# A change to a kernel

A Trainium2 kernel in raw Bass. Each change is traced through the code before it is run; then its result is given, and at the end why.

## The inputs

From the reference program:

~~~python
D_MODEL = 1024
BATCH = 1
SEQ = 512
DEPTH = 2
RG_WIDTH = D_MODEL // 2
RG_BLOCKS = 8
RG_BLOCK = RG_WIDTH // RG_BLOCKS
CONV_WIDTH = 4
RG_C = 8.0
GLA_HEADS = 4
GLA_VDIM = D_MODEL // 2
GLA_KDIM = GLA_VDIM // 2
GLA_HK = GLA_KDIM // GLA_HEADS
GLA_HV = GLA_VDIM // GLA_HEADS
GLA_LOWRANK = 16
GLA_GATE_TAU = 16.0
GLA_CHUNK = 64
EVEN_IN = 2 * RG_WIDTH + 2 * GLA_KDIM + 2 * GLA_VDIM + GLA_LOWRANK
MIX_WIDTH = RG_WIDTH + GLA_VDIM
FOX_HEADS = 16
FOX_HD = D_MODEL // FOX_HEADS
FOX_BLOCK = 128
ODD_IN = 4 * D_MODEL + FOX_HEADS
D_FF = 4 * D_MODEL
N_EVEN = (DEPTH + 1) // 2
N_ODD = DEPTH // 2
ALPHA = (2 * DEPTH) ** 0.25
BETA = (8 * DEPTH) ** -0.25
LN_EPS = 1e-5
RMS_EPS = 1e-6
HEAD_DIM = 64
ATTN_SCALE = HEAD_DIM ** -0.5
ROPE_THETA = 10000.0
Q_BLOCK = 128
NEG_INF = -1e30
NORM_EPS = 1e-6
A_HEADS = D_MODEL // (4 * HEAD_DIM)
A_KV_HEADS = max(1, A_HEADS // 2)
A_WINDOW = 128
B_HEADS = D_MODEL // (4 * HEAD_DIM)
B_KV_HEADS = 1
CMP_STRIDE = 16
SLC_LEN = 64
def setup_inputs(seed=0):
    out = dict(first_inputs(seed))
    for name, value in second_inputs(seed + 1).items():
        if name != "x":
            out[name + "_2"] = value
    return out
def setup_inputs(seed=0):
    import zlib
    import numpy as np
    out = dict(_drawn_inputs(seed))
    spreads = {}
    factors = {'ev_conv_b': 3.51,
     'ev_rg_ba': 54.325,
     'ev_rg_bx': 37.568,
     'ev_gla_w_up': 3.088,
     'ev_gla_b_up': 8.0,
     'ev_gla_norm_g': 6.621,
     'od_b_f': 37.488,
     'od_q_norm_g': 8.0,
     'od_k_norm_g': 8.0,
     'mlp_b1': 3.945,
     'mlp_b2': 2.772,
     'ada_b_2': 3.769,
     'attn_sinks_2': 8.0,
     'cmp_k_w1_2': 4.316,
     'cmp_k_w2_2': 4.387,
     'cmp_pe_k_2': 8.0,
     'cmp_pe_v_2': 8.0,
     'gdn_norm_2': 2.7}
    for name, (base, spread) in spreads.items():
        noise = np.random.default_rng([zlib.crc32(name.encode()), seed]).standard_normal(out[name].shape)
        drawn = base * np.exp(spread * noise) if base else spread * noise
        out[name] = jnp.asarray(drawn.astype(out[name].dtype))
    for name, factor in factors.items():
        out[name] = (out[name] * factor).astype(out[name].dtype)
    return out
~~~

## The kernel

This version passes the check below. Parts that the changes do not touch are left out, as marked.

~~~python
import collections
import numpy as np
import concourse.bass as bass
from concourse import mybir
from concourse.alu_op_type import AluOpType as ALU
P = 128
D = 1024
T = 512
KT = D // P
NTB = T // P
RING = 4
NSPLIT = 3
# ... lines 13 to 17 left out
NEG = -1e30
# ... lines 19 to 33 left out
class Columns:
    def __init__(self, items):
        self.at, self.n = {}, 0
        for name, width in items:
# ... lines 38 to 45 stand in the diff
                ("fox_bf", 1), ("fox_qg", 1), ("fox_kg", 1), ("mlp_b1", 64), ("mlp_b2", 16), ("c2", 8),
                ("final", 8)])
VEC2 = Columns([("norm_mix", 8), ("norm_ffn", 8), ("conv_w", 48), ("gdn_norm", 1), ("sinks", 4),
                ("A_log", 4), ("dt_bias", 4), ("pe_k", 16), ("pe_v", 16)])
def constants():
    out = np.zeros((P, CONST.n), np.float32)
    def put(name, a, rows=P):
        c, w = CONST.at[name]
        out[:rows, c:c + w] = np.asarray(a, np.float32).reshape(rows, w)
    r, c = np.arange(P)[:, None], np.arange(P)[None, :]
    same = r // 64 == c // 64
    put("ident", r == c)
    put("ones", np.ones((P, P)))
    put("mean", np.full((P, P), 1.0 / D))
    put("one64", same)
    put("mean64", same / 64.0)
    put("tri", same & (r <= c))
    rot = np.zeros((P, P))
    for h in (0, 64):
        for d in range(32):
            rot[h + 32 + d, h + d] = -1.0
            rot[h + d, h + 32 + d] = 1.0
# ... lines 68 to 76 stand in the diff
    put("chunk_reset", np.broadcast_to(t % 64 != 0, (P, T)))
    inv = (1.0 / (10000.0 ** (np.arange(0, 64, 2, dtype=np.float32) / 64))).astype(np.float32)
    ang = (t.astype(np.float32)[None, :] * inv[:, None]).astype(np.float32)
    put("cos", np.tile(np.cos(ang), (4, 1)))
    put("sin", np.tile(np.sin(ang), (4, 1)))
    ends = np.arange(N_CMP) * 16 + 31
    valid = ends[None, None, :] <= (np.arange(NTB)[None, :, None] * P + np.arange(P)[:, None, None])
    put("cmp_add", np.where(valid, 0.0, NEG))
# ... lines 85 to 87 left out
def causal_rows():
    out = np.zeros((P, T), np.float32)
    out[:, T - P:] = np.where(np.arange(P)[None, :] <= np.arange(P)[:, None], 0.0, NEG)
# ... lines 91 to 100 left out
def panels_of(w):
    k, n = w.shape
    pk, pn = -k % D, -n % P
# ... lines 104 to 117 left out
    def put(w, *keys):
        panels = panels_of(np.asarray(w))
        per = len(panels) // len(keys)
        assert per * len(keys) == len(panels), keys
        for n, key in enumerate(keys):
            data[key] = list(panels[n * per:(n + 1) * per])
# ... lines 124 to 131 left out
        for half in range(2):
# ... lines 133 to 156 left out
    for half in range(2):
# ... lines 158 to 189 left out
    two = lambda g: np.concatenate([g, g])[:, None]
# ... lines 191 to 216 left out
        for half in range(2):
# ... lines 218 to 246 left out
class Ledger:
# ... lines 248 to 254 left out
    def step(self, name, by=1):
        sem = self.sem(name)
        self.value[name] += by
        return sem, by
    def mark(self, name, *event, by=1):
        sem = self.sem(name)
        self.value[name] += by
        self.also(name, *event)
        return sem, by
    def also(self, name, *event):
        assert event not in self.made, event
        self.made[event] = (name, self.value[name])
    def last(self, name):
        return self.sem(name), self.value[name]
    def at(self, *event):
        if not self.table:
            return self.sem("unknown"), 1
        name, value = self.table[event]
        return self.sem(name), value
def build(nc, io, table):
    ev = Ledger(nc, table)
    at, mark, step, last = ev.at, ev.mark, ev.step, ev.last
# ... lines 277 to 287 left out
    U = sb("work", [P, KT, T])
    UHI = sb_alias("in_high", nc.sbuf_base, [P, KT, T], F32R)
    ULO = sb("in_low", [P, KT, T], F32R)
    U2 = sb_alias("work_2", nc.sbuf_base, [P, KT, T], F32)
    M = sb("mixer_out", [P, KT, T])
    H = sb("hidden", [P, 32, T])
# ... lines 294 to 305 left out
    COL = sb("columns", [P, 256])
# ... lines 307 to 309 left out
    def const(name, rows=P):
        c, w = CONST.at[name]
        return C[0:rows, c:c + w]
# ... lines 313 to 318 left out
    ident, ones = const("ident"), const("ones")
    EPS = {1e-5: const("eps")[:, 0:1], 1e-6: const("eps")[:, 1:2]}
    R = TMP[:, 0, 0:T]
    LNG, LNS, RB = (COL[:, 88 + 8 * z:96 + 8 * z] for z in range(3))
# ... lines 323 to 329 stand in the diff
    u_split = lambda k: (UHI[:, k, :], ULO[:, k, :])
    h_split = lambda k: (HSPLIT[:, 0, k, :], HSPLIT[:, 1, k, :])
    STAGE = 16
# ... lines 333 to 335 left out
    split_panels = [n for n, key in enumerate(KEYS) if key[0] not in WHOLE]
    split_turn = {n: i for i, n in enumerate(split_panels)}
    ada_panels = {key[1]: n for n, key in enumerate(KEYS) if key[0] == "ada"}
# ... lines 339 to 367 left out
    tok = wide(AV, 3).rearrange("p (b c) -> p b c", b=NTB)
# ... lines 369 to 371 left out
    ngc, brow, crow = gc, gl, lnq
    c4 = lambda ap: ap.rearrange("p (b h) -> p b h", b=NTB)
    xw = lambda ap: ap.rearrange("p (j n) -> p j n", j=16)
    hid = PT[:, 1, 0:4 * 32].rearrange("p (w m n) -> p w m n", w=2, m=2)
# ... lines 376 to 382 stand in the diff
    glast = COL[:, 32:64]
    ulo = lambda n: U2[:, n, :]
    gw = lambda e, n: ulo(n) if e == 0 else U[:, n, :]
    ga = lambda h: (B[0], B[6])[h % 2]
    gb_ = lambda h: (B[1], B[7])[h % 2]
    def split_tile(l, ahead_, h):
        z = (hyb_turn(l) + ahead_) % NSPLIT
# ... lines 390 to 396 stand in the diff
    v_new = (heads(5), heads(7))
    decay = glast.rearrange("p (h c) -> p h c", h=GH)
    def fox_items():
        items = []
        for hp in range(KT):
            q, k_ = (fox_tile(hp, z) for z in (0, 1))
            for b in reversed(range(NTB)):
                w_ = (b + 1) * P
                for e in range(2):
                    hr = slice(64 * e, 64 * e + 64)
# ... lines 407 to 410 left out
    def hyb_items():
        items = []
        add, mul, c0 = const("cmp_add"), const("cmp_mul"), CONST.at["band"][0]
        for hp in range(2):
            for b in range(NTB):
# ... lines 416 to 424 left out
        for hp in range(2):
            for b in range(NTB):
# ... lines 427 to 429 left out
                causal = const("chunk_reset")[:, T - w_:T]
                halves = [(slice(64 * e, 64 * e + 64), B[5][64 * e:64 * e + 64, b * P:w_]) for e in range(2)]
                for hr, out in halves:
                    items.append(dict(q=H[hr, BQ + hp, b * P:w_], k=kcmp[hr, :], width=N_CMP, gates=gates(0), out=out,
                                      mask=add[:, cols], valid=mul[:, cols], v=[vcmp], start=True, stop=False))
                for hr, out in halves:
                    items.append(dict(q=H[hr, BQR + hp, b * P:w_], k=H[hr, KS2, 0:w_], width=w_, gates=gates(1), out=out,
                                      mask=causal, v=[vsw[:, c, 0:64] for c in range(b + 1)], start=False, stop=False))
                for hr, out in halves:
                    items.append(dict(q=H[hr, BQR + hp, b * P:w_], k=H[hr, KW2, 0:w_], width=w_, gates=gates(2), out=out,
                                      mask=causal, v=[vsw[:, c, 64:128] for c in range(b + 1)], start=False, stop=True))
# ... lines 441 to 443 left out
    def delta_steps():
        out = []
        for pair in range(2):
            hs = (2 * pair, 2 * pair + 1)
# ... lines 448 to 454 stand in the diff
    HYB_SLOTS, FOX_SLOTS = 34, 34
    STEPS = {(1 + n // 2, n % 2): what for n, what in enumerate(delta_steps())}
    assert len(STEPS) <= 2 * (HYB_SLOTS - 1)
# ... lines 458 to 463 left out
    def tensor_program():
# ... lines 465 to 474 left out
        def gemm(key, x, ktiles=KT, ready=None):
            bank = gemm_bank(key)
# ... lines 477 to 545 left out
        def even():
# ... lines 547 to 579 left out
            for m in range(2):
                pe.wait_ge(*at("gla_ke", m))
                if m == 0:
                    pe.wait_ge(*at("v_out", NTB - 1))
# ... lines 584 to 632 left out
        def paired_attention(name, items, probs, turn_banks, slots, begin, fill, out_free):
            n = len(items) // 2
            for d in range(slots):
# ... lines 636 to 656 left out
                for z in range(2):
                    if z:
                        fill(d, 1)
                    if 1 <= d <= n:
                        i = 2 * d - 2 + z
                        w, bank = items[i]["width"], turn_banks[i % len(turn_banks)]
# ... lines 663 to 669 left out
        def fox():
            gemm(("fl",), u_split, ready=lambda k: ("norm_out", "ln", 1, k))
            gemm_tok(("fv", 0), 4, 2, 512, ("fv", 0), B[4:8])
            def norm(hp, z):
                bank = gemm_bank(("fnorm", hp, z))
# ... lines 675 to 695 left out
            def out_free(d):
                if d % 4 == 0:
                    if d == 0:
                        pe.wait_ge(*at("fv_out", 1, NTB - 1))
# ... lines 700 to 702 left out
        def hybrid(l):
# ... lines 704 to 746 left out
            pe.wait_ge(*at("tok_out", l, NTB - 1))
# ... lines 748 to 823 left out
            paired_attention(("hyb", l), hyb_items(), HYB_PROBS, [B[4]], HYB_SLOTS, begin, fill, out_free)
        def delta_step(l, name, *which):
            if name == "rows":
                h, = which
# ... lines 828 to 841 stand in the diff
                ins.then_inc(*mark("tensor_gdn", "gdn_tok", l, h))
            elif name == "kk":
                h, = which
# ... lines 845 to 895 stand in the diff
                pe.wait_ge(*at("scan_state", l, c))
                if c == 0:
                    pe.wait_ge(*at("gdn_uw", l, 3))
                for h in range(GH):
                    ins = pe.matmul(B[0][o:o + 64, h * P:h * P + P], wt(l, h)[:, ck], ST2[:, h, :], start=True, stop=True)
# ... lines 901 to 903 left out
                for h in range(GH):
                    pe.matmul(bo[:, h * 64:h * 64 + 64], ST2[:, h, :], H[:, h, ck], start=(h == 0), stop=False,
                              skip_group_check=True)
            elif name == "kv":
                c, = which
                b, o, ck, VN, bo = c // 2, 64 * (c % 2), chunk(c), v_new[c % 2], B[6 + c % 2]
                pe.wait_ge(*at("scan_vnew", l, c))
                if c < 7:
                    for h in range(GH):
                        ins = pe.matmul(B[1][:, h * P:h * P + P], H[o:o + 64, KDEC + h, blk(b)], VN[o:o + 64, h, :],
# ... lines 914 to 920 stand in the diff
        even()
        project(lambda m: ("even_out", m), 0, lambda k: ("even_low", k))
        layer_norm(0)
# ... lines 924 to 933 left out
    def vector_program():
        prepared = 0
        def low(n):
            z = split_turn[n] % NSPLIT
            v.wait_ge(*at("high", n))
            v.tensor_tensor(WLO[:, z, :], ring[:, n % RING, :], WHI[:, z, :].bitcast(F32),
                            ALU.subtract).then_inc(*mark("weights_low", "low", n))
# ... lines 941 to 956 left out
        def softplus_neg(sem, out, x, tmp, event):
# ... lines 958 to 960 left out
            v.tensor_tensor(out, tmp, out, ALU.subtract).then_inc(*mark(sem, "softplus_neg", event))
            v.wait_ge(*last(sem))
        def conv4(sem, src, tile, wcol, bias, event):
            v.tensor_scalar(tile, src[:, 0:T], wcol(0), bias, ALU.mult,
                            ALU.add if bias is not None else ALU.bypass).then_inc(*step(sem))
# ... lines 966 to 969 left out
        def partial_sum(sem, total, tiles, m, event):
            if 1 <= m <= KT - 3:
                if ev.value.get(sem):
                    v.wait_ge(*last(sem))
                v.tensor_tensor(total, tiles(0) if m == 1 else total, tiles(m), ALU.add).then_inc(
# ... lines 975 to 979 left out
        def residual(key, i, m, event):
            prepare(ahead(key))
            v.wait_ge(*at("evicted", key))
            v.scalar_tensor_tensor(X[:, m, :], X[:, m, :], ALPHA, TMP[:, m % 2, 0:T], ALU.mult,
                                   ALU.add).then_inc(*mark("residual", *event))
        def gated(key, m, gcol_, event):
            prepare(ahead(key))
            v.wait_ge(*at("gemm", key))
            v.scalar_tensor_tensor(X[:, m, :], B_of(key)[:, :], gcol_[:, m:m + 1], X[:, m, :], ALU.mult,
                                   ALU.add).then_inc(*mark("residual", "evicted", key))
            ev.also("residual", *event)
        def layer_norm(i, gcol_, bcol, mod):
            v.wait_ge(*at("ln_mean", i, KT - 1))
            for k in range(KT):
                v.wait_ge(*at("res", i, k))
                v.tensor_tensor(X[:, k, :], X[:, k, :], B[2][:, :], ALU.subtract).then_inc(
                    *mark("vector_norm", "ln_centre", i, k))
            if mod is not None:
# ... lines 998 to 1001 left out
                v.tensor_tensor(LNS, LNS, mod[:, 0:8], ALU.add).then_inc(*mark("modulations", "ln_shift", i))
# ... lines 1003 to 1010 left out
        def norm_split(event, gain, shift):
            def tile_low(k):
                v.wait_ge(*at("norm_high", *event, k))
                v.scalar_tensor_tensor(ULO[:, k, :], H[:, STAGE + k, :], shift(k), UHI[:, k, :].bitcast(F32), ALU.add,
                                       ALU.subtract).then_inc(*mark("vector_norm", "norm_out", *event, k))
# ... lines 1016 to 1024 left out
        def input_low(k, src, high, event):
            v.wait_ge(*at(*high))
            v.tensor_tensor(ULO[:, k, :], src, UHI[:, k, :].bitcast(F32), ALU.subtract).then_inc(
                *mark("vector_norm", *event))
        def hidden_low(at_, tmp, high, event):
            v.wait_ge(*at(*high))
            v.tensor_tensor(HSPLIT[:, 1, at_, :], tmp, HSPLIT[:, 0, at_, :].bitcast(F32), ALU.subtract).then_inc(
                *mark("vector_mlp", *event))
        def mlp(l, i, mod):
            for half in range(2):
                for j in range(HALF):
# ... lines 1036 to 1039 left out
                    v.tensor_tensor(h, h, h, ALU.mult).then_inc(*mark("vector_mlp", "up_square", l, half, j))
                    hidden_low(j, h, ("up_high", l, half, j), ("up_low", l, half, j))
                if half == 0:
# ... lines 1043 to 1047 left out
                    v.tensor_tensor(gb, gb, RB, ALU.add).then_inc(*mark("modulations", "mlp_gate", l))
# ... lines 1049 to 1097 left out
                v.tensor_tensor_scan(bc, const("chunk_reset"), la, 0.0, ALU.mult, ALU.add).then_inc(
                    *mark(sem, "gla_cum", m))
# ... lines 1100 to 1158 left out
        def paired_attention(name, items, probs, turn_banks, slots, bias, fill, end):
            n, sem = len(items) // 2, "vector_attention"
            for d in range(slots):
# ... lines 1162 to 1195 left out
                if 1 <= d <= n:
                    i = 2 * d - 1
                    w, bank = items[i]["width"], turn_banks[i % len(turn_banks)]
# ... lines 1199 to 1228 left out
                v.tensor_tensor(part, part, const("causal"), ALU.add).then_inc(*step("vector_attention"))
# ... lines 1230 to 1250 left out
        def hybrid(l):
# ... lines 1252 to 1260 left out
            def rope(key, dst):
# ... lines 1262 to 1265 left out
                v.tensor_tensor(TMP[:, 1, 0:T], B[2][:, :], const("sin"), ALU.mult).then_inc(*mark(sem, "rope_sin", key))
                v.tensor_tensor(dst, rope_raw(key), const("cos"), ALU.mult).then_inc(*step(sem))
                v.wait_ge(*last(sem))
                v.tensor_tensor(dst, dst, TMP[:, 1, 0:T], ALU.add).then_inc(*mark(sem, "rope", key))
# ... lines 1270 to 1276 left out
            def windows(which, src, pos):
                x, base = H[:, XK + which, 0:16 * N_CMP], M[:, src, :]
                v.wait_ge(*at("evicted", (("kc", "vc")[which], l)))
                for jp in range(16):
                    v.tensor_scalar(x[:, jp * N_CMP:(jp + 1) * N_CMP], base[:, 2 * jp:2 * jp + 16 * (N_CMP - 1) + 1:16],
                                    vec2(pos, jp, jp + 1), None, ALU.add).then_inc(
# ... lines 1283 to 1299 left out
            for b in range(NTB):
                v.tensor_tensor(x[:, b, :], sm[:, b, 12:16], vec2("dt_bias"), ALU.add).then_inc(*step(sem))
# ... lines 1302 to 1305 left out
            for b in range(NTB):
                v.scalar_tensor_tensor(x[:, b, :], c4(gc)[:, b, :], -1.0, COL[:, 84:88], ALU.mult, ALU.mult).then_inc(
                    *(mark(sem, "gcol", l) if b == NTB - 1 else step(sem)))
# ... lines 1309 to 1329 left out
            if l == 0:
                v.wait_ge(*at("causal"))
# ... lines 1332 to 1375 left out
        def delta_columns(l, part):
            sem = "vector_gdn"
            if part == 0:
                v.wait_ge(*at("l2_ln", l))
                v.wait_ge(*at("decay_sums", l))
                v.scalar_tensor_tensor(bege, lnk, -0.5, gc, ALU.mult, ALU.add).then_inc(*step(sem))
                v.tensor_tensor(COL[:, 64:80], lnq, lnk, ALU.subtract).then_inc(*step(sem))
                v.wait_ge(*last(sem))
                v.scalar_tensor_tensor(crow, lnq, -0.5, gc, ALU.mult, ALU.add).then_inc(*step(sem))
                v.wait_ge(*last(sem))
                v.scalar_tensor_tensor(ngc, lnk, -0.5, gc, ALU.mult, ALU.subtract).then_inc(*step(sem))
                v.wait_ge(*last(sem))
                v.tensor_tensor(gle, gl, ngc, ALU.add).then_inc(*mark(sem, "gdn_exponents", l))
            else:
                v.wait_ge(*at("gdn_exp", l))
                v.tensor_tensor(bege, bege, beta, ALU.mult).then_inc(*step(sem))
                v.tensor_tensor(brow, brow, beta, ALU.mult).then_inc(*mark(sem, "gdn_cols", l))
# ... lines 1393 to 1440 stand in the diff
            elif name == "q":
# ... lines 1442 to 1457 stand in the diff
                c, = which
                b, o, VN = c // 2, 64 * (c % 2), v_new[c % 2]
                v.wait_ge(*at("scan_w", l, c))
                v.tensor_tensor(VN[o:o + 64, :, :], H[o:o + 64, UT:UT + GH, blk(b)],
                                B[0][o:o + 64, :].rearrange("p (h e) -> p h e", h=GH), ALU.subtract).then_inc(
                                    *mark(sem, "scan_vnew", l, c))
                if c < 7:
                    v.tensor_tensor(state[(c + 1) % 2], state[c % 2], decay[:, :, c:c + 1].broadcast_to([P, GH, P]),
# ... lines 1466 to 1468 left out
            elif name == "kv":
                c, = which
                if c < 7:
                    after_c = state[(c + 1) % 2]
                    v.wait_ge(*at("scan_kv", l, c))
                    v.tensor_tensor(after_c, after_c, B[1][:, :].rearrange("p (h e) -> p h e", h=GH), ALU.add).then_inc(
# ... lines 1475 to 1479 left out
        v.tensor_scalar(scales, scales, 1.0, None, ALU.add).then_inc(*step("modulations"))
        scales = V1[:, c0 + 96:c0 + 192].rearrange("p (s x) -> p s x", x=24)[:, :, 8:16]
        v.tensor_scalar(scales, scales, 1.0, None, ALU.add).then_inc(*step("modulations"))
        v.wait_ge(*last("modulations"))
        for n in range(4):
            for k in (2 * n, 2 * n + 1):
# ... lines 1486 to 1488 left out
                v.tensor_scalar(H[:, STAGE + k, :], X[:, k, :], MODS[:, 8 + k:9 + k], MODS[:, k:k + 1], ALU.mult,
                                ALU.add).then_inc(*mark("vector_start", "u_stage", k))
# ... lines 1491 to 1511 left out
    def scalar_program():
        prepared = 0
        def high(n):
# ... lines 1515 to 1518 left out
            s.activation(WHI[:, i % NSPLIT, :], ring[:, n % RING, :], ACT.Copy).then_inc(*mark("weights_high", "high", n))
# ... lines 1520 to 1530 left out
        def evict_blocks(gemm_event, last_panel, banks, dst, width, event):
            prepare(ahead(last_panel))
            s.wait_ge(*at(*gemm_event))
            for b in range(NTB):
                s.activation(dst(b), banks[b][:, 0:width], ACT.Copy).then_inc(*mark("scalar_evict", *event, b))
        def input_high(k, src, ready, event):
            s.wait_ge(*at(*ready))
            s.activation(UHI[:, k, :], src, ACT.Copy).then_inc(*mark("scalar_norm", *event))
# ... lines 1539 to 1541 left out
        def softplus(sem, x, tmp, event):
            s.activation(tmp, x, ACT.Abs).then_inc(*step(sem))
            s.wait_ge(*last(sem))
            s.activation(tmp, tmp, ACT.Exp, scale=-1.0).then_inc(*step(sem))
            s.wait_ge(*last(sem))
            s.activation(tmp, tmp, ACT.Ln, bias=1.0).then_inc(*mark(sem, "softplus", event))
        def inv_sqrt(sem, bank, eps, out, event, scale=1.0, key=None):
            s.activation(out, bank[:, :], ACT.Ln, bias=EPS[eps], scale=scale).then_inc(
                *(step(sem) if key is None else mark(sem, "evicted", key)))
            s.wait_ge(*last(sem))
            s.activation(out, out, ACT.Exp, scale=-0.5).then_inc(*mark(sem, *event))
        def residual(key, m, gcol_, bias, before):
# ... lines 1554 to 1558 left out
            if bias is None:
                s.activation(tmp, B_of(key)[:, :], ACT.Copy, scale=gcol_[:, m:m + 1]).then_inc(
# ... lines 1561 to 1697 left out
        def paired_attention(name, items, probs, turn_banks, slots, fill, end):
            n, sem = len(items) // 2, "scalar_attention"
            for d in range(slots):
# ... lines 1701 to 1712 left out
                if 1 <= d <= n:
                    i = 2 * d - 2
                    w, bank = items[i]["width"], turn_banks[i % len(turn_banks)]
# ... lines 1716 to 1772 left out
        def hybrid(l):
# ... lines 1774 to 1794 left out
                s.activation(H[:, m, :], H[:, m, :], ACT.Silu).then_inc(*mark(sem, "conv_done", l, m))
# ... lines 1796 to 1821 left out
            for name, dst in (("kc", KC), ("vc", VC)):
# ... lines 1823 to 1825 left out
                s.activation(M[0:64, dst, :], B_of(key)[0:64, :], ACT.Copy).then_inc(*step("scalar_evict"))
                s.wait_ge(*at("cmp_edge", name, l))
                s.activation(M[64:P, dst, 0:T - 1], B_of(key)[64:P, 1:T], ACT.Copy).then_inc(
# ... lines 1829 to 1831 left out
            s.wait_ge(*at("tok_out", l, NTB - 1))
            for src, dst, event in ((sm[:, :, 16:20], c4(beta), "hyb_gates"), (sm[:, :, 0:12], sm[:, :, 32:44], "nsa_gates")):
                s.activation(dst, src, ACT.Exp, scale=-1.0).then_inc(*step(sem))
# ... lines 1835 to 1837 left out
                s.activation(dst, dst, ACT.Exp, scale=-1.0).then_inc(*mark(sem, event, l))
            s.wait_ge(*at("gcol_neg", l))
            softplus(sem, gcol, gl, ("gcol", l))
            s.activation(COL[:, 84:88], vec2("A_log"), ACT.Exp).then_inc(*mark(sem, "a_exp", l))
# ... lines 1842 to 1874 left out
            s.activation(H[0:64, CMP, 0:N_CMP], B[2][0:64, 0:N_CMP], ACT.Copy).then_inc(*step(sem))
            s.activation(H[64:P, CMP, 0:N_CMP], B[4][64:P, 0:N_CMP], ACT.Copy).then_inc(*step(sem))
            s.activation(vcmp, B[3][0:N_CMP, 0:64], ACT.Copy).then_inc(*mark(sem, "cmp_done", l))
# ... lines 1878 to 1881 left out
            s.activation(lnq, B[6][:, 0:16], ACT.Ln, bias=const("eps")[:, 2:3], scale=float(P)).then_inc(*step(sem))
# ... lines 1883 to 1920 left out
        def attention_and_delta(l):
            def fill(d, part):
                if (d, part) == (0, 0):
                    s.wait_ge(*at("gdn_exponents", l))
                    s.activation(glast, B[7][:, 32:64], ACT.Exp).then_inc(*step("scalar_gdn"))
                    s.activation(brow, COL[:, 64:80], ACT.Exp, scale=0.5).then_inc(*step("scalar_gdn"))
                    s.activation(gle, gle, ACT.Exp).then_inc(*step("scalar_gdn"))
                    s.activation(bege, bege, ACT.Exp).then_inc(*mark("scalar_gdn", "gdn_exp", l))
                if (d, part) in STEPS:
                    delta_step(l, *STEPS[d, part])
            def end(d):
                if d in HYB_ENDS:
                    t = HYB_ENDS[d]
                    s.wait_ge(*at("hyb", l, "product", d))
                    s.activation(M[:, t, :], B[5][:, :], ACT.Copy).then_inc(*mark("scalar_hybrid", "hyb_mix", l, t))
            paired_attention(("hyb", l), hyb_items(), HYB_PROBS, [B[4]], HYB_SLOTS, fill, end)
        def delta_step(l, name, *which):
            sem = "scalar_gdn"
# ... lines 1939 to 1947 stand in the diff
                s.wait_ge(*at("gdn_tok", l, h))
                for dst, bank, scale in ((gw(e, VBT), gb_(h), beta), (H[:, KDEC + h, :], ga(h), gle)):
                    if scale is gle:
                        s.wait_ge(*at("gdn_kbg", l, h))
                    for b in range(NTB):
# ... lines 1953 to 1971 stand in the diff
                    input_high(c - 1, M[:, c - 1, :], ("hyb_mix", l, c - 1), ("hyb_high", l, c - 1))
            elif name == "kv":
                c, = which
                s.wait_ge(*at("scan_o", l, c))
                s.activation(M[:, 4:8, chunk(c)], B[6 + c % 2][:, 0:256].rearrange("p (h t) -> p h t", h=GH),
                             ACT.Copy).then_inc(*mark(sem, "scan_out", l, c))
# ... lines 1978 to 2018 left out
    def gpsimd_program():
# ... lines 2020 to 2022 left out
        for hd in range(FOX_H):
            if hd >= 4:
                g.wait_ge(*at("fox", "max", 8 * ((hd - 4) // 2) + 6 + hd % 2))
            g.dma_start(fox_bias(hd), io["forget"][hd:hd + 1, :].broadcast_to([P, T])).then_inc(
# ... lines 2027 to 2078 left out
~~~

## The check

Each version is built for the chip and then run in the instruction-level simulator with its race detector on. The run must end, and the outputs must be finite and agree with the reference within bounds. A version can fail by a data race, a semaphore race, a deadlock, NaN or inf, wrong values, a read of memory that it has not written, or a refusal by the build. The simulator fills memory that was never written with NaN and refuses most reads of bytes that still belong to an earlier tile. The race detector takes semaphore waits and drains, with what follows from them, as order. Queue order serves between TensorE's matmuls and transposes, except in the row-tile case below; on another engine it does not order a compute instruction's write after an earlier compute instruction's read, whatever the distance. It also counts as data races, when nothing orders them, two engines on one PSUM bank and 32-partition quadrant, reads included; two matmuls from different row tiles of one tiling mode into one bank and quadrant; and two Pool instructions in which different Q7 cores both read or both write the same 16 partitions, the cores being counted from each operand's start partition. A wait on an engine's compute instruction covers its earlier compute instructions. Most reads of SBUF or PSUM bytes last written under another tensor's name are refused, padding included.

## Change 1, to the kernel above

~~~diff
--- before.py
+++ after.py
@@ -38,8 +38,8 @@
             self.at[name] = (self.n, width)
             self.n += width
 CONST = Columns([("ident", 128), ("ones", 128), ("mean", 128), ("one64", 128), ("mean64", 128), ("tri", 128),
-                 ("rot", 128), ("band", 128), ("causal", 128), ("decay_mask", 128), ("strict", 128),
-                 ("levels", 6 * 128), ("gla_mask", 64), ("chunk_reset", T), ("cos", T), ("sin", T),
+                 ("rot", 128), ("band", 128), ("causal", 128), ("decay_mask", 64), ("ident64", 64),
+                 ("levels", 6 * 64), ("gla_mask", 64), ("chunk_reset", T), ("cos", T), ("sin", T),
                  ("cmp_add", NTB * N_CMP), ("cmp_mul", NTB * N_CMP), ("eps", 3)])
 VEC1 = Columns([("c", 8), ("ada_b", N_ADA), ("ln_g", 32), ("ln_b", 32), ("conv_w", 16), ("conv_b", 4),
                 ("rg_ba", 4), ("rg_bx", 4), ("rg_lam", 4), ("gla_b", 2), ("gla_g", 4), ("gla_up", 256),
@@ -68,9 +68,10 @@
     put("rot", rot)
     put("causal", np.where(c <= r, 0.0, NEG))
     put("band", np.where(c > r, 0.0, NEG))
-    put("decay_mask", np.where(same & (r <= c), 0.0, NEG))
-    put("strict", same & (r < c))
-    put("levels", np.stack([((c >> k) & 1 == 1) & ((r >> k) & 1 == 0) & (r >> (k + 1) == c >> (k + 1))
+    i, j = np.arange(P)[:, None] % 64, np.arange(64)[None, :]
+    put("decay_mask", np.where(i <= j, 0.0, NEG))
+    put("ident64", i == j)
+    put("levels", np.stack([((j >> k) & 1 == 1) & ((i >> k) & 1 == 0) & (i >> (k + 1) == j >> (k + 1))
                             for k in range(6)], 1))
     put("gla_mask", np.tile(np.triu(np.ones((64, 64))), (2, 1)))
     t = np.arange(T)
@@ -323,7 +324,9 @@
     blk = lambda b: slice(b * P, b * P + P)
     chunk = lambda c: slice(c * 64, c * 64 + 64)
     r4 = lambda ap: ap.rearrange("p (b c) -> p b c", b=NTB)
-    over = lambda ap: ap.rearrange("p (a c) -> p a c", a=1).broadcast_to([P, NTB, P])
+    over = lambda ap: ap.rearrange("p (a c) -> p a c", a=1).broadcast_to([P, 2 * NTB, 64])
+    r8 = lambda ap: ap.rearrange("p (n c) -> p n c", n=2 * NTB)
+    half = lambda z: slice(64 * z, 64 * z + 64)
     wide = lambda a, n=4: H[:, a:a + n, :].rearrange("p a t -> p (a t)")
     u = lambda k: U[:, k, :]
     mix = lambda k: M[:, k, :]
@@ -376,7 +379,7 @@
     kcmp, vcmp = H[:, CMP, 0:N_CMP], H[0:N_CMP, CMP, 64:128]
     GM, GF = COL[:, 96:104], COL[:, 104:112]
     UT, KDEC = 4, 8
-    KBT, ATL, XM, XTM, PM, KBG, VBT, EG = range(8)
+    PMB, ATL, XM, XTM, PM, KBG, VBT, EG = range(8)
     CMPM = M[:, 0:4, :].rearrange("p (n h) t -> p n (h t)", h=2)
     CMPW = CMPM.rearrange("p n (k c) -> p n k c", k=KT)
     CMPW2 = PT[:, 0, 0:2 * P].rearrange("p (m c) -> p m c", m=2)
@@ -390,7 +393,11 @@
         return (W2HI if h < 2 else W2LO)[:, z, (h % 2) * T:(h % 2) * T + T]
     qk = lambda l, h: split_tile(l, 1, h)
     wt = lambda l, h: split_tile(l, 2, h)
-    level_mask = lambda e, k: M[:, 4 + 2 * e + k % 2, :]
+    pk = lambda e, n: U2[:, n, 256 * e:256 * e + 256]
+    pkb = lambda e, n, z, b: U2[half(z), n, 256 * e + 64 * b:256 * e + 64 * b + 64]
+    level_pair = lambda k: M[:, 4 + k % 2, :]
+    level_block = lambda e, k, z, b: M[half(z), 4 + k % 2, 256 * e + 64 * b:256 * e + 64 * b + 64]
+    out64 = lambda bank, z, b: bank[half(z), 64 * b:64 * b + 64]
     lev = const("levels")
     heads = lambda n: ulo(n).rearrange("p (h e) -> p h e", h=GH)
     state = (heads(4), heads(6))
@@ -448,7 +455,7 @@
             out += [(name, h) for name in ("rows", "tok", "kk") for h in hs] + [("xt", hs)]
             for k in range(1, 5):
                 out += [("p", hs, k)] + [("q", h, k) for h in hs]
-            out += [("p", hs, 5), ("last", hs)] + [("uw", h) for h in hs]
+            out += [("p", hs, 5), ("last", hs), ("uw", hs, 0), ("uw", hs, 1)]
         for c in range(8):
             out += [("scan", c), ("kv", c)]
         return out
@@ -828,14 +835,17 @@
                 pe.wait_ge(*(at("gdn_cols", l) if h < 2 else at("gdn_uw", l, h - 2)))
                 for b in range(NTB):
                     pe.matmul(ga(h)[:, blk(b)], c4(crow)[:, b, h:h + 1].broadcast_to([P, P]), ident, start=True, stop=True)
-                    ins = pe.matmul(gb_(h)[:, blk(b)], c4(brow)[:, b, h:h + 1].broadcast_to([P, P]), ident,
-                                    start=True, stop=True)
+                for n, x in enumerate((brow, crow)):
+                    for b in range(NTB):
+                        for z in range(2):
+                            ins = pe.matmul(out64(gb_(h), z, NTB * n + b), c4(x)[:, b, h:h + 1].broadcast_to([P, 64]),
+                                            ident[:, half(z)], start=True, stop=True)
                 ins.then_inc(*mark("tensor_gdn", "gdn_rows", l, h))
             elif name == "tok":
                 h, = which
                 pe.wait_ge(*at("conv_done", l, 8 + h))
                 pe.wait_ge(*at("gdn_eg", l, h))
-                pe.wait_ge(*at("gdn_kbt", l, h))
+                pe.wait_ge(*at("gdn_pmb", l, h))
                 for bank, src in ((ga(h), 4 + h), (gb_(h), 8 + h)):
                     for b in range(NTB):
                         ins = pe.transpose(bank[:, blk(b)], H[:, src, blk(b)], ident)
@@ -845,51 +855,70 @@
                 e = h % 2
                 pe.wait_ge(*at("gdn_kbg", l, h))
                 pe.wait_ge(*at("gdn_kdec", l, h))
-                for b in range(NTB):
-                    pe.matmul(ga(h)[:, blk(b)], H[:, 4 + h, blk(b)], gw(e, KBT)[:, blk(b)], start=True, stop=True)
-                    ins = pe.matmul(gb_(h)[:, blk(b)], H[:, 4 + h, blk(b)], H[:, h, blk(b)], start=True, stop=True)
+                for bank, src in ((ga(h), 4 + h), (gb_(h), h)):
+                    for b in range(NTB):
+                        for z in range(2):
+                            ins = pe.matmul(out64(bank, z, b), H[:, 4 + h, chunk(2 * b + z)], H[:, src, chunk(2 * b + z)],
+                                            start=True, stop=True)
                 ins.then_inc(*mark("tensor_gdn", "gdn_kk", l, h))
             elif name == "xt":
-                for e, h in enumerate(which[0]):
+                for h in which[0]:
                     pe.wait_ge(*at("gdn_xtm", l, h))
+                for turn_ in range(2):
                     for b in range(NTB):
-                        ins = pe.transpose(ga(h)[:, blk(b)], gw(e, XTM)[:, blk(b)], ident)
-                    ins.then_inc(*mark("tensor_gdn", "gdn_xt", l, h))
+                        for e, h in enumerate(which[0]):
+                            z = turn_ ^ e
+                            ins = pe.matmul(out64(ga(h), z, b), pkb(e, XTM, z, b), const("ident64")[half(z), :],
+                                            start=True, stop=True)
+                ins.then_inc(*mark("tensor_gdn", "gdn_xt", l, which[0]))
             elif name == "p":
                 hs, k = which
-                for e, h in enumerate(hs):
-                    pe.wait_ge(*at("gdn_mask", l, h, k))
+                pe.wait_ge(*at("gdn_mask", l, hs, k))
+                for h in hs:
                     pe.wait_ge(*at("gdn_xm", l, h, k))
                     if k > 1:
                         pe.wait_ge(*at("gdn_xtm_k", l, h, k - 1))
+                for turn_ in range(2):
                     for b in range(NTB):
-                        ins = pe.matmul(gb_(h)[:, blk(b)], level_mask(e, k)[:, blk(b)], gw(e, XM)[:, blk(b)],
-                                        start=True, stop=True)
-                    ins.then_inc(*mark("tensor_gdn", "gdn_p", l, h, k))
+                        for e, h in enumerate(hs):
+                            z = turn_ ^ e
+                            ins = pe.matmul(out64(gb_(h), z, b), level_block(e, k, z, b), pkb(e, XM, z, b),
+                                            start=True, stop=True)
+                ins.then_inc(*mark("tensor_gdn", "gdn_p", l, hs, k))
             elif name == "q":
                 h, k = which
                 e = h % 2
                 pe.wait_ge(*at("gdn_pc", l, h, k))
-                for b in range(NTB):
-                    ins = pe.matmul(ga(h)[:, blk(b)], gw(e, XTM)[:, blk(b)], gw(e, PM)[:, blk(b)], start=True, stop=True)
+                for turn_ in range(2):
+                    for b in range(NTB):
+                        z = turn_
+                        pe.matmul(out64(ga(h), z, b), pkb(e, XTM, z, b), pkb(e, PM, z, b), start=True, stop=True)
+                        z = 1 - turn_
+                        ins = pe.matmul(out64(gb_(h), z, b), pkb(e, PM, z, b), pkb(e, XTM, z, b), start=True, stop=True)
                 ins.then_inc(*mark("tensor_gdn", "gdn_q", l, h, k))
-                for b in range(NTB):
-                    ins = pe.matmul(gb_(h)[:, blk(b)], gw(e, PM)[:, blk(b)], gw(e, XTM)[:, blk(b)], start=True, stop=True)
-                ins.then_inc(*mark("tensor_gdn", "gdn_qt", l, h, k))
             elif name == "last":
-                for e, h in enumerate(which[0]):
+                for h in which[0]:
                     pe.wait_ge(*at("gdn_pc", l, h, 5))
+                for turn_ in range(2):
                     for b in range(NTB):
-                        ins = pe.matmul(gb_(h)[:, blk(b)], gw(e, PM)[:, blk(b)], gw(e, XTM)[:, blk(b)], start=True, stop=True)
-                    ins.then_inc(*mark("tensor_gdn", "gdn_qt", l, h, 5))
+                        for e, h in enumerate(which[0]):
+                            z = turn_ ^ e
+                            ins = pe.matmul(out64(gb_(h), z, b), pkb(e, PM, z, b), pkb(e, XTM, z, b), start=True, stop=True)
+                ins.then_inc(*mark("tensor_gdn", "gdn_last", l, which[0]))
             elif name == "uw":
-                h, = which
-                e = h % 2
-                pe.wait_ge(*at("gdn_xtm_k", l, h, 5))
-                for b in range(NTB):
-                    pe.matmul(ga(h)[:, blk(b)], gw(e, XTM)[:, blk(b)], gw(e, VBT)[:, blk(b)], start=True, stop=True)
-                    ins = pe.matmul(gb_(h)[:, blk(b)], gw(e, KBG)[:, blk(b)], gw(e, XTM)[:, blk(b)], start=True, stop=True)
-                ins.then_inc(*mark("tensor_gdn", "gdn_uwt", l, h))
+                hs, turn_ = which
+                for e, h in enumerate(hs):
+                    if turn_ == 0:
+                        pe.wait_ge(*at("gdn_xtm_k", l, h, 5))
+                    else:
+                        pe.wait_ge(*at("gdn_uw_half", l, h))
+                    for b in range(NTB):
+                        z = turn_
+                        pe.matmul(ga(h)[half(z), blk(b)], pkb(e, XTM, z, b), gw(e, VBT)[half(z), blk(b)], start=True, stop=True)
+                        z = 1 - turn_
+                        ins = pe.matmul(gb_(h)[:, chunk(2 * b + z)], gw(e, KBG)[half(z), blk(b)], pkb(e, XTM, z, b),
+                                        start=True, stop=True)
+                    ins.then_inc(*mark("tensor_gdn", "gdn_uwt" if turn_ else "gdn_uw_half", l, h))
             elif name == "scan":
                 c, = which
                 o, ck, ST2, bo = 64 * (c % 2), chunk(c), state[c % 2], B[6 + c % 2]
@@ -914,7 +943,7 @@
                                         start=True, stop=True)
                     ins.then_inc(*mark("tensor_gdn", "scan_kv", l, c))
                 for h in range(GH):
-                    ins = pe.matmul(bo[:, h * 64:h * 64 + 64], VN[o:o + 64, h, :], qk(l, h)[o:o + 64, ck], start=False,
+                    ins = pe.matmul(bo[:, h * 64:h * 64 + 64], VN[o:o + 64, h, :], qk(l, h)[o:o + 64, 64 * b:64 * b + 64], start=False,
                                     stop=True, skip_group_check=True)
                 ins.then_inc(*mark("tensor_gdn", "scan_o", l, c))
         pe.wait_ge(*at("loads"))
@@ -1393,48 +1422,54 @@
         def delta_step(l, name, *which):
             sem = "vector_gdn"
             col = lambda a, h: c4(a)[:, :, h:h + 1].broadcast_to([P, NTB, P])
-            def level(e, h, k):
-                v.tensor_tensor(r4(level_mask(e, k)), r4(gw(e, ATL)), over(lev[:, k * P:(k + 1) * P]), ALU.mult).then_inc(
-                    *mark(sem, "gdn_mask", l, h, k))
+            def level(hs, k):
+                v.tensor_tensor(r8(level_pair(k)), r8(U2[:, ATL, :]), over(lev[:, k * 64:(k + 1) * 64]), ALU.mult).then_inc(
+                    *mark(sem, "gdn_mask", l, hs, k))
             def inner(e, h):
-                v.tensor_tensor(qk(l, h), gb_(h)[:, :], gw(e, PM), ALU.mult).then_inc(*step(sem))
+                v.tensor_tensor(qk(l, h)[:, 0:256], gb_(h)[:, 0:256], pk(e, PM), ALU.mult).then_inc(*step(sem))
+            def with_beta(e, h):
+                v.wait_ge(*at("gdn_pm", l, h))
+                v.tensor_tensor(pk(e, PMB), pk(e, PM), gb_(h)[:, 0:256], ALU.mult).then_inc(*mark(sem, "gdn_pmb", l, h))
             if name == "rows":
                 h, = which
                 e = h % 2
                 v.wait_ge(*at("gdn_rows", l, h))
                 for b in range(NTB):
-                    v.scalar_tensor_tensor(gw(e, PM)[:, blk(b)], ga(h)[:, blk(b)], c4(ngc)[:, b, h:h + 1],
-                                           const("decay_mask"), ALU.add, ALU.add).then_inc(
+                    v.scalar_tensor_tensor(pk(e, PM)[:, 64 * b:64 * b + 64], gb_(h)[:, 256 + 64 * b:320 + 64 * b],
+                                           c4(ngc)[:, b, h:h + 1], const("decay_mask"), ALU.add, ALU.add).then_inc(
                                                *(mark(sem, "gdn_decay", l, h) if b == NTB - 1 else step(sem)))
-                v.wait_ge(*at("conv_done", l, 4 + h))
-                v.tensor_tensor(gw(e, KBT), H[:, 4 + h, :], gb_(h)[:, :], ALU.mult).then_inc(*mark(sem, "gdn_kbt", l, h))
+                if e == 1:
+                    with_beta(0, h - 1)
             elif name == "tok":
                 h, = which
                 e = h % 2
+                if e == 0:
+                    with_beta(1, h + 1)
                 v.wait_ge(*at("gdn_tok", l, h))
                 v.tensor_tensor(r4(gw(e, KBG)), r4(ga(h)[:, :]), col(bege, h), ALU.mult).then_inc(*mark(sem, "gdn_kbg", l, h))
             elif name == "kk":
                 h, = which
                 e = h % 2
                 v.wait_ge(*at("gdn_kk", l, h))
-                v.tensor_tensor(gw(e, ATL), ga(h)[:, :], gw(e, PM), ALU.mult).then_inc(*step(sem))
-                v.wait_ge(*last(sem))
-                v.tensor_tensor(r4(gw(e, XM)), r4(gw(e, ATL)), over(lev[:, 0:P]), ALU.mult).then_inc(*step(sem))
-                v.wait_ge(*last(sem))
-                v.tensor_tensor(r4(gw(e, XTM)), over(ident), r4(gw(e, XM)), ALU.subtract).then_inc(
-                    *mark(sem, "gdn_xtm", l, h))
+                v.tensor_tensor(pk(e, ATL), ga(h)[:, 0:256], pk(e, PMB), ALU.mult).then_inc(*step(sem))
                 if e == 0:
                     inner(e, h)
+                else:
+                    v.wait_ge(*last(sem))
+                    v.tensor_tensor(r8(U2[:, XM, :]), r8(U2[:, ATL, :]), over(lev[:, 0:64]), ALU.mult).then_inc(*step(sem))
+                    v.wait_ge(*last(sem))
+                    v.tensor_tensor(r8(U2[:, XTM, :]), over(const("ident64")), r8(U2[:, XM, :]), ALU.subtract).then_inc(
+                        *mark(sem, "gdn_xtm", l, h))
+                    ev.also(sem, "gdn_xtm", l, h - 1)
+                    inner(e, h)
             elif name == "xt":
-                inner(1, which[0][1])
-                for e, h in enumerate(which[0]):
-                    level(e, h, 1)
+                level(which[0], 1)
             elif name == "p":
                 hs, k = which
-                for e, h in enumerate(hs):
-                    if k < 5:
-                        v.wait_ge(*at("gdn_p", l, h, k))
-                        level(e, h, k + 1)
+                if k < 5:
+                    if k > 1:
+                        v.wait_ge(*at("gdn_p", l, hs, k - 1))
+                    level(hs, k + 1)
                 if k == 1:
                     for e, h in enumerate(hs):
                         v.tensor_tensor(H[:, h, :], H[:, h, :], gw(e, EG), ALU.mult).then_inc(*step(sem))
@@ -1442,16 +1477,16 @@
                 h, k = which
                 e = h % 2
                 v.wait_ge(*at("gdn_q", l, h, k))
-                v.tensor_tensor(gw(e, XM), gw(e, XM), ga(h)[:, :], ALU.subtract).then_inc(*mark(sem, "gdn_xm", l, h, k + 1))
-                v.wait_ge(*at("gdn_qt", l, h, k))
-                v.tensor_tensor(gw(e, XTM), gw(e, XTM), gb_(h)[:, :], ALU.subtract).then_inc(*mark(sem, "gdn_xtm_k", l, h, k))
+                v.tensor_tensor(pk(e, XM), pk(e, XM), ga(h)[:, 0:256], ALU.subtract).then_inc(*mark(sem, "gdn_xm", l, h, k + 1))
+                v.tensor_tensor(pk(e, XTM), pk(e, XTM), gb_(h)[:, 0:256], ALU.subtract).then_inc(
+                    *mark(sem, "gdn_xtm_k", l, h, k))
             elif name == "last":
+                v.wait_ge(*at("gdn_last", l, which[0]))
                 for e, h in enumerate(which[0]):
-                    v.wait_ge(*at("gdn_qt", l, h, 5))
-                    v.tensor_tensor(gw(e, XTM), gw(e, XTM), gb_(h)[:, :], ALU.subtract).then_inc(
+                    v.tensor_tensor(pk(e, XTM), pk(e, XTM), gb_(h)[:, 0:256], ALU.subtract).then_inc(
                         *mark(sem, "gdn_xtm_k", l, h, 5))
             elif name == "uw":
-                if which[0] == 3:
+                if which == ((2, 3), 1):
                     v.wait_ge(*at("gdn_uwt", l, 3))
                     v.memset(state[0], 0.0).then_inc(*mark(sem, "scan_state", l, 0))
             elif name == "scan":
@@ -1939,9 +1974,10 @@
             if name == "rows":
                 h, = which
                 e = h % 2
+                s.wait_ge(*at("gdn_rows", l, h))
+                s.activation(gw(e, EG), ga(h)[:, :], ACT.Exp).then_inc(*mark(sem, "gdn_eg", l, h))
                 s.wait_ge(*at("gdn_decay", l, h))
-                s.activation(gw(e, EG), ga(h)[:, :], ACT.Exp).then_inc(*mark(sem, "gdn_eg", l, h))
-                s.activation(gw(e, PM), gw(e, PM), ACT.Exp).then_inc(*step(sem))
+                s.activation(pk(e, PM), pk(e, PM), ACT.Exp).then_inc(*mark(sem, "gdn_pm", l, h))
             elif name == "tok":
                 h, = which
                 e = h % 2
@@ -1953,19 +1989,21 @@
                         ins = s.activation(dst[:, blk(b)], bank[:, blk(b)], ACT.Copy, scale=c4(scale)[:, b, h:h + 1])
                         ins.then_inc(*(mark(sem, "gdn_kdec", l, h) if scale is gle and b == NTB - 1 else step(sem)))
             elif name == "xt":
+                s.wait_ge(*at("gdn_xt", l, which[0]))
                 for e, h in enumerate(which[0]):
-                    s.wait_ge(*at("gdn_xt", l, h))
-                    s.activation(gw(e, XM), ga(h)[:, :], ACT.Copy).then_inc(*mark(sem, "gdn_xm", l, h, 1))
+                    s.activation(pk(e, XM), ga(h)[:, 0:256], ACT.Copy).then_inc(*mark(sem, "gdn_xm", l, h, 1))
             elif name == "p":
                 hs, k = which
+                s.wait_ge(*at("gdn_p", l, hs, k))
                 for e, h in enumerate(hs):
-                    s.wait_ge(*at("gdn_p", l, h, k))
-                    s.activation(gw(e, PM), gb_(h)[:, :], ACT.Copy).then_inc(*mark(sem, "gdn_pc", l, h, k))
+                    s.activation(pk(e, PM), gb_(h)[:, 0:256], ACT.Copy).then_inc(*mark(sem, "gdn_pc", l, h, k))
             elif name == "uw":
-                h, = which
-                s.wait_ge(*at("gdn_uwt", l, h))
-                s.activation(H[:, UT + h, :], ga(h)[:, :], ACT.Copy).then_inc(*step(sem))
-                s.activation(wt(l, h), gb_(h)[:, :], ACT.Copy).then_inc(*mark(sem, "gdn_uw", l, h))
+                hs, turn_ = which
+                if turn_:
+                    for h in hs:
+                        s.wait_ge(*at("gdn_uwt", l, h))
+                        s.activation(H[:, UT + h, :], ga(h)[:, :], ACT.Copy).then_inc(*step(sem))
+                        s.activation(wt(l, h), gb_(h)[:, :], ACT.Copy).then_inc(*mark(sem, "gdn_uw", l, h))
             elif name == "scan":
                 c, = which
                 if 1 <= c <= 3:
~~~

### Trace

1. Hunks in order.
- CONST: `decay_mask` becomes 64 wide, `strict` becomes `ident64` (64), `levels` becomes 6*64.
- `constants()`: the masks use i = p % 64 and j in 0..63.
- `over` broadcasts to [P, 8, 64]; `r8` and `half` are new.
- Slot 0 of the work tiles becomes `PMB`.
- `pk`, `pkb`, `level_pair`, `level_block`, `out64` address U2, M[4..5] and PSUM halves.
- `delta_steps`: `("uw", h)` becomes `("uw", hs, 0)`, `("uw", hs, 1)`.
- PE: rows, tok, kk, xt, p, q, last, uw in B[0], B[1], B[6], B[7]; the `qk` slice in kv.
- Vector: level, inner, with_beta, and the steps rows, tok, kk, xt, p, q, last, uw.
- Scalar: rows, xt, p, uw.

2. Layout. At partition p = 64z+i, column 64b+j of a packed tile holds entry (i, j) of chunk 2b+z. `pk(e, n)` is `U2[:, n, 256*e:256*e+256]`, so n = 0..4 of both heads fit in U2[0..4]. KBG, VBT and EG stay in `gw`: U2[5..7] and U[5..7]. Scan tiles `heads(4)`..`heads(7)` reuse U2[4..7]. `levels` stacks to (128, 6, 64), reshaped to 384 columns: correct. `band` and `causal` stay adjacent, as code starting at `CONST.at["band"][0]` may need.

3. Step count. Per pair: 6+1, then 4*3, then p5, last, uw, uw: 23. Two pairs 46, scan 16: 62, and the limit is 2*33 = 66.

4. PE rows. `out64(gb_(h), z, NTB*n+b)` has K=128, M=64, N=64; entry [i, j] is x[64z+j]. brow fills columns 0..255, crow 256..511. Vector reads `gb_(h)[:, 256+64*b:320+64*b]`, adds ngc per partition and the [P,64] mask: shapes agree, one PSUM input. Does scalar now collide with vector, as it waits only on `gdn_rows`? Scalar reads ga(h), vector gb(h): other banks. The old EG bytes of pair 2 were last read by vector at p, k=1; PE rows for h=2 waits `gdn_uw` of 0, which follows `gdn_xtm_k`, a later vector increment. Ordered.

5. with_beta. For h=0 it runs at vector's rows step of h=1, waits `gdn_pm` (scalar's exp of h=0), and reads B[1] columns 0..255. PE tok of 0 waits `gdn_pmb` and `gdn_eg` before overwriting B[0] and B[1]. For h=1 it runs at the head of vector's tok of 0, before that step's `gdn_tok` wait. A cycle? PE tok 0 needs vector's rows 1 step; vector's tok 0 needs scalar's rows 1; PE tok 1 needs vector's tok 0. Every dependency points to an earlier step, and p at (4,1) already needs xt at (4,0), the same spacing. No cycle. Pair 2 repeats it.

6. The removed wait `conv_done` 4+h: vector no longer reads H[:, 4+h] there. PE tok waits `conv_done` 8+h, a later event of the scalar stream, before its reads. Vector's H[:, h] multiply at p, k=1 comes after `gdn_kk`, which inherits it, and EG is covered by `gdn_pm`.

7. kk. Out [64, 64] is k_i·k_j in ga, k_i·q_j in gb, columns 0..255. ATL = kk*PMB; beta scales column j, as KBT did. For e=1 the code waits `last(sem)`, which includes head 0's ATL, then builds XM and XTM over all 512 columns, with waits between. `ev.also` names h-1 once per pair: no duplicate event. inner(1) reads B[7] and PM; PE p1 waits `gdn_mask` of level 1, incremented after it, so neither B[7] nor PM changes too early.

8. Row tiles. xt, p, q and last use K=64 at partitions 64z and write output half(z): row tile 0 goes to quadrants 0-1, row tile 1 to 2-3. Trip turn 0, b=0: e0 z=0 to B[0] lower, e1 z=1 to B[6] upper. Turn 1, b=3: e0 z=1 to B[0] upper, e1 z=0 to B[6] lower. The Trainium skill on PSUM places the conflict at one bank and one quadrant, so these are clear. Both operands start on the same half each time, `ident64[half(z), :]` included.

9. uw is different: `gb_(h)[:, chunk(2*b+z)]` has K=64 and M=128, so both row tiles write all four quadrants of B[1]. Turn 0 writes only z=1, turn 1 only z=0. Is there an order between them? Turn 1 opens with `pe.wait_ge(*at("gdn_uw_half", l, h))`, set on turn 0's last matmul for that h. That closes it. ga: row tile 0 to lower, row tile 1 to upper. The later `start=True` clears bits, not data, as the Trainium skill's PSUM page says. Scalar evicts only after `gdn_uwt`.

10. Level buffers. `level_pair(k)` alternates M[5], M[4]. At p k=1 level 2 goes to M[4], last read in pair 1 by p4, long waited for. At k=2 the wait on `gdn_p` of 1 precedes overwriting M[5]; k=3 waits p2 for M[4]; k=4 waits p3 for M[5]. k=5 writes none. Pair 2's level 1 overwrites M[5] after `gdn_last` of pair 1. PE waits `gdn_mask` (hs, k) each time; the keys match.

11. Doubling loop. p writes gb after `gdn_xm` (h, k) and `gdn_xtm_k` (h, k-1), so vector's reads of ga and gb are done. Scalar copies PM after `gdn_p`, set after earlier q reads of PM. q waits `gdn_pc` for its own h and overwrites ga(h), gb(h). Vector waits `gdn_q` (last matmul of both products), then updates XM and XTM. k=4 marks `gdn_xm` 5, which p5 uses. last waits `gdn_pc` 5; vector waits `gdn_last`. Reads cover only 256 written columns.

12. Scan. `which == ((2, 3), 1)` matches the tuple, so state[0] = U2[4] is cleared after `gdn_uwt` of 3, when PM has no reader left. `qk(l, h)[o:o+64, 64*b:64*b+64]` picks chunk c = 2b+z, with b bound in kv; inner wrote those 256 columns under the same tensor. State[1] (U2[6], VBT) and v_new (U2[5], U2[7]) are written after `scan_w`, whose PE work follows uw.

13. Names. The packed reads through `pk` and `pkb` use U2, written through U2 beforehand. `half` is shadowed in `mlp` only by that function's own loop variable. Uses of `strict`, `over` or a rebinding of `half` in left-out lines cannot be checked.

14. Weighing. Constants, layout, waits, banks and row tiles all close. The riskiest access is gb in uw, written by both row tiles over all quadrants; the `gdn_uw_half` wait closes it. The next is the later with_beta read of gb, closed by PE tok's `gdn_pmb` wait. The forecast is a pass, with some doubt left for unseen lines.

Verdict before the run: it passes the check (chance of passing: 84 in 100).

### Result

The version passed the check.

## Why change 1 passed

A near version failed with a data race:

~~~text
PsumBankConflict: PSUM bank conflict (core 0): PE WRITE(bank1) and the earlier PE WRITE(bank1) both use PSUM bank 1, partitions 0-31, and nothing orders them: the earlier instruction is PE instruction #6576 and engine PE is only synchronized with PE instructions through #6565. PSUM collision: two Tensor Engine matmuls from different row tiles (stationary operands at SBUF partitions 64 and 0, tiling mode 64x128) write the same PSUM bank quadrant (partitions 0-127 and 0-127) without ordering. The PE array runs different row tiles of one tiling mode concurrently; on trn2 this is NRT error 1004 (PSUM_COLLISION) at 4 or more fp32 columns per matmul and silently wrong sums at 1-2 columns.
[cut]
~~~

From that version to this one (the hunks that bear on the fault; 3 others are left out):

~~~diff
--- before.py
+++ after.py
@@ -907,8 +907,10 @@
                 ins.then_inc(*mark("tensor_gdn", "gdn_last", l, which[0]))
             elif name == "uw":
-                h, = which
-                e = h % 2
-                pe.wait_ge(*at("gdn_xtm_k", l, h, 5))
-                for turn_ in range(2):
+                hs, turn_ = which
+                for e, h in enumerate(hs):
+                    if turn_ == 0:
+                        pe.wait_ge(*at("gdn_xtm_k", l, h, 5))
+                    else:
+                        pe.wait_ge(*at("gdn_uw_half", l, h))
                     for b in range(NTB):
                         z = turn_
@@ -917,5 +919,5 @@
                         ins = pe.matmul(gb_(h)[:, chunk(2 * b + z)], gw(e, KBG)[half(z), blk(b)], pkb(e, XTM, z, b),
                                         start=True, stop=True)
-                ins.then_inc(*mark("tensor_gdn", "gdn_uwt", l, h))
+                    ins.then_inc(*mark("tensor_gdn", "gdn_uwt" if turn_ else "gdn_uw_half", l, h))
             elif name == "scan":
                 c, = which
~~~

Most exposed is the W product in `uw`. `gb_(h)[:, chunk(2 * b + z)]` takes K = 64 rows from `half(z)` and M = 128 columns from KBG, so row tile 64 (turn 0, z = 1) and row tile 0 (turn 1, z = 0) both write partitions 0-127 of one bank. The skill's PSUM page says software must order matmuls from different row tiles into one bank, and queue order does not do so.

The near version ran both turns inside one step under `for turn_ in range(2):` after a single `gdn_xtm_k` wait. Its message fits: PSUM bank 1, stationary operands at SBUF partitions 64 and 0, tiling mode 64x128, partitions 0-127 and 0-127. The message names no source line; `gb_(h)` with even h, which is B[1], is the likely pair.

This version marks `gdn_uw_half` on turn 0's last matmul for each h, and turn 1 opens with `pe.wait_ge(*at("gdn_uw_half", l, h))`. The U product into `ga(h)[half(z), blk(b)]` needs no such wait for collisions, because its two row tiles write different quadrants. The p, q, xt and last products also write `half(z)`, in separate quadrants.

On a chip. No chip run of this version is shown, and a pass in the simulator leaves that open.

The trace in hindsight. The forecast was right. Step 9 decided it: it found M = 128, both row tiles over all four quadrants of B[1], and the closing wait, whose absence is the fault of the near version. Recounted: 23 steps per pair, 62 in all against 66; levels 2 to 5 go to M[4], M[5], M[4], M[5]. Step 6 rests partly on left-out lines, since the order of the `conv_done` marks is not printed, and step 13 on unseen uses of `strict`, `over` and `half`. The pass settles both for the checker.

To carry over. When full-array matmuls are split into 64-row halves, compare each output's partitions with its row tile: where two row tiles of one tiling mode write the same bank and quadrant, look for a wait or an explicit drain between them, as queue order on TensorE does not serve.
